# A change to a kernel

A Trainium2 kernel in raw Bass. Each change is traced through the code before it is run; then its result is given, and at the end why.

## The inputs

From the reference program:

~~~python
D_MODEL = 1024
BATCH = 1
SEQ = 256
DEPTH = 2
D_POOL = D_MODEL // 2
POOL_WINDOWS = (2, 4, 8, 16)
N_POOL_GROUPS = len(POOL_WINDOWS)
POOL_GROUP = D_POOL // N_POOL_GROUPS
D_ATTN = D_MODEL // 2
HEAD_DIM = 64
N_HEADS = D_ATTN // HEAD_DIM
DILATED_PATTERNS = ((128, 1), (512, 4), (2048, 16))
Q_BLOCK = 128
D_IN = D_POOL + 3 * D_ATTN
D_FF = 2816
N_EXPERTS = 8
TOP_K = 2
D_FF_EXPERT = 3584
EPS = 1e-6
N_DENSE = (DEPTH + 1) // 2
N_MOE = DEPTH // 2
D_MIX = D_MODEL
N_HEADS_A = 4
N_HEADS_B = 4
N_HEADS_C = D_MIX // HEAD_DIM - N_HEADS_A - N_HEADS_B
ROPE_DIM = HEAD_DIM // 4
ROPE_THETA = 500000.0
MOBA_BLOCK = 256
MOBA_TOPK = 3
DSA_TOPK = 256
IDX_HEADS = 8
IDX_DIM = 64
N_MOD = 9
RMS_EPS = 1e-6
NEG = -1e30
D_IN_2 = sum(SPLIT_SIZES)
_drawn_inputs = setup_inputs
def setup_inputs(seed=0):
    out = dict(first_inputs(seed))
    for name, value in second_inputs(seed + 1).items():
        if name != "x":
            out[name + "_2"] = value
    return out
def setup_inputs(seed=0):
    import zlib
    import numpy as np
    out = dict(_drawn_inputs(seed))
    spreads = {}
    factors = {'b_ada_2': 2.671, 'norm_g_2': 2.771, 'qk_g_2': 8.0, 'out_g_2': 4.263}
    for name, (base, spread) in spreads.items():
        noise = np.random.default_rng([zlib.crc32(name.encode()), seed]).standard_normal(out[name].shape)
        drawn = base * np.exp(spread * noise) if base else spread * noise
        out[name] = __import__('jax').numpy.asarray(drawn.astype(out[name].dtype))
    for name, factor in factors.items():
        out[name] = (out[name] * factor).astype(out[name].dtype)
    return out
~~~

## The kernel

This version passes the check below. Parts that the changes do not touch are left out, as marked.

~~~python
from contextlib import ExitStack
import concourse.bass as bass
import numpy as np
from concourse import mybir
P = 128
T = 256
D = 1024
KB = D // P
TT = T // P
D_FF = 2816
D_FFX = 3584
NE = 8
# ... lines 13 to 17 left out
HD = 64
N_MOD = 9
EPS = 1e-6
NEG = -1e30
# ... lines 22 to 32 left out
IN_COLS = IN1_V, IN2_V
QKV_DST = (4, 5, 8, 9, None, None, None, None, 6, 7, 10, 11)
# ... lines 35 to 41 stand in the diff
ADA_PER = 2 * MODB // 4
ADA_SLOTS = 4
ADA_FFN = (0, 2, 3, 4)
MOD_BATCH = {5: 1, 6: 2, 7: 2, 8: 3, 9: 4, 10: 4}
STREAM = [IN1, OUTP, FF, IN1, OUTP, NE * FX] + [FF, IN2, OUTP, FF] * 2
STARTS = [sum(STREAM[:i]) for i in range(len(STREAM) + 1)]
N_TILES = STARTS[-1]
IN_STAGE = (0, 3, 7, 11)
# ... lines 50 to 52 left out
HEAD_AT = {n: i for i, n in enumerate(HEADS)}
SECOND_AT = {n: i for i, n in enumerate(n for n in HEADS if HEADS[n] in FFN_STAGE)}
CAT_FIRST = 4
# ... lines 56 to 59 left out
SPLITS = [STARTS[i] - (STREAM[MOE_STAGE] if i > MOE_STAGE else 0) for i in range(len(STREAM) + 1)]
SPLIT_INPUTS = ["n0", "c0", "n1", "n2", "c1", "n5", "n6", "c2", "n7", "n8", "n9", "c3", "n10"]
# ... lines 62 to 70 stand in the diff
N_CONST = _at
VEC = {}
_at = 0
for _n, _w in (("norm_mix", 2 * KB), ("norm_ffn", 2 * KB), ("final", KB), ("cat_g", 2 * KB),
               ("norm_g", 6 * KB), ("out_g", 2 * KB), ("qk_g", 8), ("b_ada", 2 * MODB), ("eps", 1)):
    VEC[_n] = (_at, _w)
    _at += _w
N_VEC = _at
EPS_AT = VEC["eps"][0]
def build(nc, x_in, wstream, astream, crow, wpool, wrouter, vectors, consts, out):
    fp32 = mybir.dt.float32
# ... lines 82 to 86 left out
    with ctx:
        def sb(name, shape, dtype=fp32):
            return ctx.enter_context(nc.sbuf_tensor(name, shape, dtype))
        def sem(name):
            return ctx.enter_context(nc.semaphore(name))
# ... lines 92 to 95 left out
        hT = sb("hT", [P, KB, T])
# ... lines 97 to 99 left out
        sq = sb("sq", [P, KB, T])
        proj = sb("proj", [P, 21, T])
# ... lines 102 to 113 left out
        o_sq = sq[:, 0:2, :], proj[:, 6:8, :]
# ... lines 115 to 117 left out
        st_d = branch[:, 0:4 * 2 * (T + P)].rearrange("p (b i t) -> p b i t", b=4, i=2)
        st_a = [sm[:, :, :].rearrange("p k t -> p (k t)")[:, i * (T + P):(i + 1) * (T + P)] for i in range(2)]
        st_a += [spare[:, a:a + T + P] for a in (T + P, 4 * T)]
        norm_s = pT[:, 0:2, :, :].rearrange("p a k t -> p a (k t)")
# ... lines 122 to 130 left out
        zeros = branch[:, 0:D]
# ... lines 132 to 148 left out
        both = sb("both", [P, 3 * KB + 1])
# ... lines 150 to 152 left out
        vec = sb("vec", [P, N_VEC])
        wp = proj[:, 16:20, :].rearrange("p (g h) (i f) -> p (g h i) f", g=4, i=2)
        wr = sb("wr", [P, KB, NE])
        def C(name):
            a, w = CONST[name]
            return cst[:, a:a + w]
        def V(name, i=0, n=None):
            a, w = VEC[name]
            return vec[:, a + i:a + i + (n or 1)]
        ps = ctx.enter_context(nc.psum_tensor("ps", [P, 8, 512], fp32))
        Y = ps[:, 0:4, :].rearrange("p b (h t) -> p (b h) t", h=2)
        SS = ps[:, 6, :]
# ... lines 165 to 219 left out
        css_ready = sem("css_ready")
        o_squares = sem("o_squares")
        co_squares = sem("co_squares")
        cat_root = sem("cat_root")
        cat_ready = sem("cat_ready")
# ... lines 225 to 277 left out
        qsq_ready = sem("qsq_ready")
        qss_ready = sem("qss_ready")
# ... lines 280 to 286 stand in the diff
        ir_ready = sem("ir_ready")
        ir_used = sem("ir_used")
        zt_ready = sem("zt_ready")
        l_ready = sem("l_ready")
        sp_ready = sem("sp_ready")
        spm_ready = sem("spm_ready")
# ... lines 293 to 299 stand in the diff
        counts = {"dve": 0, "act": 0, "pool": 0}
        def after(engine, name, instruction):
# ... lines 302 to 366 left out
            return (2, 4)[h] if h < 2 else (1, 0, 2)[(h - 2) % 3]
        def after_bank(h):
# ... lines 369 to 376 stand in the diff
            if HEADS[n] in FFN_STAGE:
                return slice(half * D, (half + 1) * D)
# ... lines 379 to 382 left out
        def head_half(n, k):
            if HEADS[n] not in FFN_STAGE and n:
                return {0: 0, UP // COLS: 1}.get(k)
            return {0: 0, KB // 2: 1}.get(k)
        Y_COUNT = {}
        done = 0
        for stage in Y_STAGE:
# ... lines 390 to 398 left out
        def _(sp):
# ... lines 400 to 413 left out
            sp.dma_start(vec[:, :], vectors).then_inc(x_loaded, 16)
# ... lines 415 to 417 left out
            for dst, src in ((cst[:, :], consts), (wp[:, :, :], wpool), (wr[:, :, :], wrouter)):
                sp.dma_start(dst, src).then_inc(consts_loaded, 16)
# ... lines 420 to 436 left out
        def _(pool):
# ... lines 438 to 462 left out
            def windows(m):
# ... lines 464 to 467 left out
                for i, step in enumerate((1, 2, 4, 8)):
                    dst = win[i % 2]
# ... lines 470 to 472 left out
                    after(pool, "pool", nc.gpsimd.tensor_scalar(
                        sq[:, i, 16:T], dst[:, i, 32:16 + T], 0.5 / step, None, ALU.mult))
                    after(pool, "pool", nc.gpsimd.tensor_tensor(
                        sq[:, i, 0:16], dst[:, i, 16:32], C("invcnt")[:, i * 16:(i + 1) * 16], ALU.mult))
                    src = dst
                nc.gpsimd.tensor_tensor(sq[:, 0:4, :], sq[:, 0:4, :], upad[:, :, 16:16 + T],
                                        ALU.subtract).then_inc(d_ready, 1)
            def ropes(m):
                n = len(PAIRS) * (m - 2)
                for i, (b, w) in enumerate(PAIRS):
                    pool.wait_ge(rot_ready, n + i + 1)
                    nc.gpsimd.tensor_tensor(proj[:, b:b + w, :], proj[:, b:b + w, :],
                                            C("cos").unsqueeze(1).broadcast_to([P, w, T]), ALU.mult)\
# ... lines 486 to 501 stand in the diff
                for e in range(1, NE):
                    pool.dma_start(slot_rows[e * CAP:(e + 1) * CAP, :], zeros[0:CAP, :]).then_inc(zero_rows, 16)
                pool.dma_start(slot_out[(NE - 1) * CAP:NE * CAP, :], zeros[0:CAP, :]).then_inc(zero_rows, 16)
# ... lines 505 to 507 left out
            def token_rows():
# ... lines 509 to 518 left out
                for tt in range(TT):
                    for j in range(2):
                        nc.gpsimd.indirect_dma_start(
                            ytok[:, tt, j, :], None, slot_out[:, :],
                            bass.IndirectOffsetOnAxis(ap=slot_of[:, j, tt:tt + 1], axis=0)).then_inc(rows_back, 16)
# ... lines 524 to 558 left out
        def _(act):
# ... lines 560 to 572 left out
            def inverse_root(dst, log, squares, eps, scale=1.0):
                after(act, "act", nc.scalar.activation(log, squares, ACT.Ln, scale=scale, bias=eps))
                return nc.scalar.activation(dst, log, ACT.Exp, scale=-0.5)
            def norm(n):
# ... lines 577 to 584 left out
                for k in range(KB):
                    if n:
                        act.wait_ge(x_ready, KB * (n - 1 - (n == 5)) + k + 1)
                    nc.scalar.activation(sq[:, k, :], xT[:, k, :], ACT.Square,
                                         scale=both[:, KB + k:KB + k + 1] if n == 5 else D ** -0.5)\
# ... lines 590 to 597 left out
                inverse_root(norm_s[:, 1, :], norm_s[:, 0, :], SS[:, 0:T],
                             both[:, 3 * KB:3 * KB + 1] if n == 5 else V("eps")).then_inc(norm_root, 1)
# ... lines 600 to 610 left out
                elif n >= 5:
                    for k in range(KB):
# ... lines 613 to 619 left out
                        if n == 5:
                            nc.scalar.activation(hT[:, k, :], xT[:, k, :], ACT.Square).then_inc(final_sq, 1)
# ... lines 622 to 633 left out
            def split_input(name, src, ready, before):
                for k in range(KB):
                    act.wait_ge(ready, before + k + 1)
# ... lines 637 to 653 left out
            def hi_outproj(stage):
                for i in range(2, OUTP):
                    hi_tile(stage, i)
            def in_copies(m, first=0, end=None):
                stage = IN_STAGE[m]
                for n, (i, kind, at, last) in list(enumerate(UNITS[m // 2]))[first:end]:
# ... lines 660 to 666 left out
                    else:
                        if m < 2 and 4 <= at < 8:
                            dst, scale = upad[:, at - 4, 16:16 + T], 1.0
                        else:
                            isq = at in (0, 1, 8, 9) if m < 2 else (13 <= F_ORDER[at] < 17)
                            dst = proj[:, QKV_DST[at] if m < 2 else F_ORDER[at], :]
                            scale = HD ** -0.5 if isq else 1.0
                        nc.scalar.activation(dst, ps[:, bank, 0:T], ACT.Copy, scale=scale).then_inc(in_copied, 1)
                    if last:
                        if i + 2 < STREAM[stage]:
# ... lines 677 to 688 stand in the diff
                    act.wait_ge(il_ready, at + 1)
                    if at >= 8:
# ... lines 691 to 700 left out
            def copy_out(u, b):
                tt = u % 2
# ... lines 703 to 709 stand in the diff
            def copy_turned(u):
                act.wait_ge(pt_ready, u + 1)
                if u >= 8:
                    tt = u % 2
                    act.wait_ge(o_ready, u)
                    dst = pT[:, :, 0:tt + 1, :]
                    src = ps[:, 6:8, :].rearrange("p b (h k t) -> p (b h) k t", h=2, k=TT)[:, :, 0:tt + 1, :]
                elif u % 2 == 0:
                    dst = pT[:, :, u % 4 // 2, :]
                    src = ps[:, 2:4, :].rearrange("p b (h k t) -> p (b h) k t", h=2, k=TT)[:, :, 0, :]
                else:
                    dst = proj[:, 0:4, :].rearrange("p (a b) t -> p a b t", a=2) if u % 4 == 1 else \
                        proj[:, 4:12, :].rearrange("p (a b) t -> p a b t", a=2)[:, :, 0:2, :]
                    src = ps[:, 2:4, :].rearrange("p a (b t) -> p a b t", b=2)
                nc.scalar.activation(dst, src, ACT.Copy).then_inc(pt_copied, 1)
            def pair_squares(m, b):
                act.wait_ge(o_copied, 4 * m + b - 2)
                nc.scalar.activation(proj[:, 12:14, :] if b == 4 else sq[:, 0:2, :], cat[:, b:b + 2, :],
                                     ACT.Square).then_inc(csq_ready, 1)
            def pooled(m):
# ... lines 730 to 733 left out
                                         ACT.Copy).then_inc(z_copied, 1)
                act.wait_ge(z_copied, 2 * (m + 1))
# ... lines 736 to 755 stand in the diff
                    nc.scalar.activation(a_hi[:, k, :], cat[:, k, :], ACT.Copy).then_inc(ah_ready, 1)
            def cat_norm(m):
                second_root(m)
                cat_hi(m, range(CAT_FIRST, KB))
                hi_outproj(IN_STAGE[m] + 1)
            def mixer1(m):
                u, out = 4 * m, IN_STAGE[m] + 1
# ... lines 763 to 794 left out
            def log_term(m, h):
                n = 8 * (m - 2) + h
                act.wait_ge(zt_ready, n + 1)
                if n >= 4:
                    act.wait_ge(sp_ready, n - 3)
                z = ps[:, stick_bank(h), 0:T + P]
                term = st_l[n % 4]
                after(act, "act", nc.scalar.activation(term, z, ACT.Abs))
                after(act, "act", nc.scalar.activation(term, term, ACT.Exp, scale=-1.0))
                nc.scalar.activation(term, term, ACT.Ln, bias=1.0).then_inc(l_ready, 1)
            def stick_exp(m, h):
                g = 8 * (m - 2) + h
                act.wait_ge(arg_ready, g + 1)
                if g >= 4:
                    act.wait_ge(co_ready, g - 3)
                nc.scalar.activation(st_a[g % 4], st_d[:, g % 4, 1, :], ACT.Exp, scale=-1.0).then_inc(a_exp, 1)
# ... lines 811 to 817 stand in the diff
                in_copies(m, 0, 9)
                relus(m, range(4))
# ... lines 820 to 842 left out
                exps(u + 3)
                hi_half(out, 0, 1)
# ... lines 845 to 863 stand in the diff
                log_term(m, 7)
# ... lines 865 to 867 left out
                copy_sticks(m, 1)
# ... lines 869 to 878 stand in the diff
                def chunk(c, r=0, last=False):
# ... lines 880 to 1031 left out
        def _(dve):
# ... lines 1033 to 1040 left out
            def norm(n):
# ... lines 1042 to 1060 left out
                def scaled(k):
                    if n < 4:
                        g = V("norm_ffn" if n % 2 else "norm_mix", (n // 2) * KB + k)
                        nc.vector.scalar_tensor_tensor(hT[:, k, :], xT[:, k, :], g, norm_s[:, 1, :],
                                                       ALU.mult, ALU.mult).then_inc(h_ready, 1)
                    else:
                        by = both[:, 2 * KB + k:2 * KB + k + 1] if n == 5 else gs[:, n - 5, k:k + 1]
                        nc.vector.scalar_tensor_tensor(sq[:, k, :], xT[:, k, :], by, norm_s[:, 1, :],
                                                       ALU.mult, ALU.mult).then_inc(normed, 1)
                def rest(k):
                    dve.wait_ge(ah_ready, KB * e + k + 1)
                    if n >= 5:
                        dve.wait_ge(normed, KB * (n - 5) + k + 1)
                        at = s_at(k)
                        nc.vector.scalar_tensor_tensor(
                            a_lo[:, k, :], sq[:, k, :], mod[:, (n - 5) // 3, at:at + 1], a_hi[:, k, :],
                            ALU.add, ALU.subtract).then_inc(as_ready, 1)
# ... lines 1078 to 1110 left out
            def lo_tiles(stage, tiles):
                for i in tiles:
                    for h in range(2):
                        lo(stage, i, *tile_half(stage, i, h), 2 * (SPLITS[stage] + i) + h, h == 1)
# ... lines 1115 to 1140 left out
            def divided(u):
                nk, buf, at = P * (u % 2 + 1), sm2[u % 2], 16 * (u % 2)
                dve.wait_ge(exp_ready, 4 * (u + 1))
                after(dve, "dve", nc.vector.reciprocal(small[:, at + 8:at + 12], small[:, at + 4:at + 8]))
                nc.vector.tensor_tensor(buf[:, :, 0:nk], buf[:, :, 0:nk],
                                        small[:, at + 8:at + 12].unsqueeze(2).broadcast_to([P, 4, nk]), ALU.mult)\
                    .then_inc(p_ready, 1)
            def cat_scaled(m, p):
                k = p
                if m < 2:
# ... lines 1151 to 1158 stand in the diff
                k = p
                dve.wait_ge(ah_ready, KB * SPLIT_INPUTS.index(f"c{m}") + p + 1)
                dve.wait_ge(cat_ready, KB * m + p + 1)
                nc.vector.tensor_tensor(a_lo[:, k, :], cat[:, k, :], a_hi[:, k, :],
                                        ALU.subtract).then_inc(as_ready, 1)
            def cat_norm(m):
                first = CAT_FIRST
                if m < 2:
                    dve.wait_ge(cat_root, 2 * m + 2)
                cat_scaled(m, first)
                for p in range(first + 1, KB):
                    cat_scaled(m, p)
                    cat_rest(m, p - 1)
                cat_rest(m, KB - 1)
                lo_tiles(IN_STAGE[m] + 1, range(2, OUTP))
            def lo_outproj(m, j, h):
                stage = IN_STAGE[m] + 1
                lo(stage, j, h * TILE // 2, (h + 1) * TILE // 2, 2 * (SPLITS[stage] + j) + h, h == 1)
            def mixer1(m):
# ... lines 1178 to 1192 left out
                dve.wait_ge(cat_root, 2 * m + 1)
                for p in range(first):
                    cat_scaled(m, p)
                lo_outproj(m, 0, 1)
                divided(u + 3)
                for p in range(first):
                    cat_rest(m, p)
                for h in range(2):
                    lo_outproj(m, 1, h)
                cat_norm(m)
            def mixer2(m):
                l = m - 2
# ... lines 1205 to 1215 stand in the diff
                    dve.wait_ge(rot_ready, n + 1)
                    if n >= 2:
                        dve.wait_ge(rope_ready, n - 1)
                    term = rope_t[:, i % 2, 0:w, :]
                    after(dve, "dve", nc.vector.tensor_tensor(
                        term, ps[:, 7 - i % 2, 0:w * T].rearrange("p (b t) -> p b t", t=T),
                        C("sin").unsqueeze(1).broadcast_to([P, w, T]), ALU.mult))
                    dve.wait_ge(cos_ready, n + 1)
                    nc.vector.tensor_tensor(proj[:, b:b + w, :], proj[:, b:b + w, :], term, ALU.add)\
                        .then_inc(rope_ready, 1)
                def indexed(i):
# ... lines 1227 to 1234 left out
                    nc.vector.scalar_tensor_tensor(select[tt][:, 0:nk], relu_l[:, i % 8, 0:nk],
                                                   vtok[:, tt, i % 8:i % 8 + 1], so_far,
                                                   ALU.mult, ALU.add).then_inc(ir_used, 1)
# ... lines 1238 to 1242 left out
                def allowed(tt):
# ... lines 1244 to 1246 left out
                    after(dve, "dve", nc.vector.scalar_tensor_tensor(sc, sc, NEG, C(f"cmask{tt}"),
                                                                     ALU.add, ALU.add))
                def softplus(h):
                    n = 8 * l + h
                    dve.wait_ge(l_ready, n + 1)
                    if n >= 4:
                        dve.wait_ge(a_exp, n - 3)
                    z = ps[:, stick_bank(h), 0:T + P]
                    after(dve, "dve", nc.vector.scalar_tensor_tensor(
                        st_d[:, n % 4, 0, :], z, 0.0, st_l[n % 4], ALU.max, ALU.add))
                    nc.vector.tensor_tensor(st_d[:, n % 4, 1, :], st_d[:, n % 4, 0, :], z,
                                            ALU.subtract).then_inc(sp_ready, 1)
# ... lines 1259 to 1268 stand in the diff
                roped(1)
                roped(2)
                lo_tiles(stage, [4])
# ... lines 1272 to 1276 left out
                lo_tiles(stage, [5])
# ... lines 1278 to 1309 left out
                lo_outproj(m, 0, 0)
                divided(u + 3)
                lo_outproj(m, 0, 1)
# ... lines 1313 to 1317 left out
                exponent(4)
                cat_scaled(m, 0)
# ... lines 1320 to 1337 stand in the diff
                def ada_block(i, n_in, at):
                    dve.wait_ge(ada_in[i % ADA_SLOTS], n_in + 16 * (i // ADA_SLOTS + 1))
                    w = ada_w[:, i % ADA_SLOTS, :]
                    nc.vector.scalar_tensor_tensor(w, w, 1.0, silu_row, ALU.mult, ALU.mult,
                                                   accum_out=at).then_inc(ada_used, 1)
                def chunk(c, r=0, last=False, blocks=()):
# ... lines 1344 to 1372 left out
                    nc.vector.tensor_tensor(hid[:, b, :], sg[:, b, :], hid[:, b, :], ALU.mult).then_inc(hid_raw, 1)
# ... lines 1374 to 1402 left out
            def final_scaled(i):
                if i == 1:
                    dve.wait_ge(final_root, 1)
                if 1 <= i <= KB // 2:
                    for k in (2 * i - 2, 2 * i - 1):
                        nc.vector.scalar_tensor_tensor(xT[:, k, :], xT[:, k, :], V("final", k), norm_s[:, 0, :],
                                                       ALU.mult, ALU.mult).then_inc(x_ready, 1)
# ... lines 1410 to 1421 left out
            def moe_wide():
# ... lines 1423 to 1426 left out
                with nc.vector.Fori(0, NE) as e:
                    nc.vector.tensor_tensor(
                        diag.rearrange("p (t c) -> p t c", t=TT),
                        C("ident").unsqueeze(1).broadcast_to([P, TT, P]),
                        rt[:, 3, :, bass.ds(e, 1)].broadcast_to([P, TT, P]), ALU.mult).then_inc(diag_wide, 1)
# ... lines 1432 to 1447 left out
                    for b in range(4):
# ... lines 1449 to 1451 left out
                        nc.vector.tensor_tensor(x2, x2, ps[:, b, :].rearrange("p (h t) -> p h t", h=2),
                                                ALU.add).then_inc(y_added, 1)
# ... lines 1454 to 1461 left out
            def moe_fast():
# ... lines 1463 to 1466 left out
                def spot(e, tt):
                    nc.vector.tensor_scalar(gplace[:, tt, 0:CAP], C("slots"), rt[:, 1, tt, e:e + 1],
                                            rt[:, 3, tt, e:e + 1], ALU.is_equal, ALU.mult).then_inc(gplace_ready, 1)
                def mix(tt, j):
                    if j == 0:
                        dve.wait_ge(rows_back, 16 * 4)
                        nc.vector.tensor_scalar(ytok[:, tt, 0, :], ytok[:, tt, 0, :], rt[:, 9, tt, 0:1], None,
                                                ALU.mult).then_inc(scaled_row, 1)
                    else:
                        dve.wait_ge(scaled_row, tt + 1)
                        nc.vector.scalar_tensor_tensor(ytok[:, tt, 0, :], ytok[:, tt, 1, :], rt[:, 10, tt, 0:1],
                                                       ytok[:, tt, 0, :], ALU.mult, ALU.add).then_inc(mixed_ready, 1)
                def add(i, half, bank):
# ... lines 1480 to 1482 left out
                    nc.vector.tensor_tensor(x4, x4, ps[:, bank:bank + 2, :].rearrange("p b (h t) -> p (b h) t", h=2),
                                            ALU.add).then_inc(ys_added, 1)
                def expert(n_e, r, last=False):
                    for c in range(FX):
# ... lines 1487 to 1489 left out
                        nc.vector.tensor_tensor(hid[0:CAP, n % 2, 0:P], sg[0:CAP, n % 2, 0:P], ps[0:CAP, 4 + n % 2, P:2 * P],
                                                ALU.mult).then_inc(xmul_ready, 1)
# ... lines 1492 to 1537 left out
            def router():
# ... lines 1539 to 1562 left out
                nc.vector.tensor_tensor(lg, oh1, oh2, ALU.add).then_inc(mask_ready, 1)
# ... lines 1564 to 1603 left out
            def modulation(g):
# ... lines 1605 to 1608 left out
                for n in ((0,), (1, 2), (3,), (4, 5))[g]:
                    l, j = divmod(n, 3)
                    scale = mod[:, l, (3 * j + 1) * KB:(3 * j + 2) * KB]
                    nc.vector.scalar_tensor_tensor(gs[:, n, :], scale, 1.0, V("norm_g", n * KB, KB),
                                                   ALU.add, ALU.mult).then_inc(mod_step, 1)
                    nc.vector.tensor_scalar(hg[:, n, :], mod[:, l, (3 * j + 2) * KB:(3 * j + 3) * KB],
                                            1.0 if j == 1 else 0.5, None, ALU.mult).then_inc(mod_step, 1)
# ... lines 1616 to 1648 left out
        def _(pe):
            mm = nc.tensor.matmul
# ... lines 1651 to 1754 left out
            def between_units(m, n):
                l, u, before = m - 2, 4 * m, UNITS_BEFORE[m]
# ... lines 1757 to 1764 stand in the diff
                        pe.wait_ge(qk_ready, 8 * l + b + w)
                    else:
                        pe.wait_ge(in_copied, before + b - 8 + w)
                    if i >= 2:
# ... lines 1769 to 1782 stand in the diff
                    r = (j % 2) * HD
                    if i == 0:
# ... lines 1785 to 1787 left out
                    mm(ps[:, index_bank(i), 0:P * (tt + 1)], proj[r:r + HD, 8 + j // 2, tt * P:(tt + 1) * P],
                       proj[r:r + HD, 12, 0:P * (tt + 1)], start=True, stop=True).then_inc(il_ready, 1)
                if n == 20:
                    pe.wait_ge(qk_ready, 8 * (l + 1))
# ... lines 1792 to 1805 left out
                    values(u + 1, 1, IDX)
                    turned(u + 2, 0)
# ... lines 1808 to 1816 stand in the diff
                    k = p
                    wait_input(f"c{m}", p)
                    pe.wait_ge(split_ready, 2 * (SPLITS[stage] + i) + k // (KB // 2) + 1)
                    for b in range(i * FB, i * FB + FB):
                        at = k * COLS + (b - i * FB) * P
                        ins = mm3(Y[:, b, :], parts(stage, i, at, at + P),
                                  (a_hi[:, k, :], a_lo[:, k, :]), p == 0 and b % 2 == 0, p == KB - 1)
                        if p == KB - 1:
                            ins.then_inc(split_used if Y_COUNT[stage, b][0] else y_done, 1)
                if m < 2:
# ... lines 1827 to 1834 left out
                    blocks(0, 0)
                    blocks(0, 1)
                    values(u + 3, 1, 256)
                    sums(m, 2)
                    blocks(0, 2)
                    blocks(0, 3)
                    sums(m, 3)
                    for p in range(CAT_FIRST):
                        blocks(1, p)
# ... lines 1844 to 1858 stand in the diff
                        blocks(i, p)
                if m >= 2:
# ... lines 1861 to 1906 left out
            def sums(m, part):
                pe.wait_ge(csq_ready, 3 * m + max(part, 1))
                if part < 2:
                    ins = column_sums(SS[:, 0:T], sq[:, 2 * part:2 * part + 2, :], part == 0, part == 1)
                else:
                    ins = column_sums(ps[:, 7, 0:T], proj[:, 12:14, :] if part == 2 else sq[:, 0:2, :],
                                      part == 2, part == 3)
                if part % 2:
                    ins.then_inc(css_ready, 1)
            def column_sums(o, squares, start=True, stop=True):
# ... lines 1917 to 1949 stand in the diff
                if h < 4:
                    pe.wait_ge(in_copied, UNITS_BEFORE[m] + (25, 25, 26, 27)[h])
                else:
                    pe.wait_ge(sp_ready, 8 * l + h - 2)
                if h == 1:
                    pe.wait_ge(s_used, 4 * m + 4)
                z = ps[:, stick_bank(h), :]
                mm(z[:, 0:T], proj[r:r + HD, 17 + b, 0:P], proj[r:r + HD, 13 + b, :],
                   start=True, stop=True)
                mm(z[:, T:T + P], proj[r:r + HD, 17 + b, P:T], proj[r:r + HD, 13 + b, P:T],
                   start=True, stop=True).then_inc(zt_ready, 1)
            def tails(m, h):
                nn = 8 * (m - 2) + h
                if h == 0:
                    pe.wait_ge(s_used, 4 * m + 4)
                elif h == 1:
                    pe.wait_ge(pt_copied, 4 * m + 4)
                else:
                    pe.wait_ge(arg_ready, nn - 1)
                pe.wait_ge(spm_ready, nn + 1)
                a = ps[:, after_bank(h), :]
                spm = st_d[:, nn % 4, 0, :]
                mm(a[:, 0:T], C("after"), spm[:, 0:T], start=True, stop=False)
                mm(a[:, P:T], ones[:, :], spm[:, T:T + P], start=False, stop=True)
                mm(a[:, T:T + P], C("after"), spm[:, T:T + P], start=True, stop=True).then_inc(af_ready, 1)
            def weigh(m, h):
# ... lines 1976 to 1982 stand in the diff
                    pe.wait_ge(o_copied, 4 * m + 4)
                if h % 2 == 0 and b >= 2:
                    pe.wait_ge(co_copied, 4 * l + b - 1)
                o = ps[r:r + HD, weigh_bank(b), :]
                v0 = IDX + 512 + h * HD
                mm(o[:, 0:T], vtok[:, 0, v0:v0 + HD], st_a[nn % 4][:, 0:T], start=True, stop=False)
                mm(o[:, P:T], vtok[:, 1, v0:v0 + HD], st_a[nn % 4][:, T:T + P], start=False,
                   stop=True).then_inc(co_ready, 1)
# ... lines 1991 to 2021 stand in the diff
                base, stage = chunks_before(f), FFN_STAGE[f]
# ... lines 2023 to 2070 left out
            def router():
# ... lines 2072 to 2097 left out
                mm(ps[:, 7, 2 * NE:3 * NE], ones[:, :], m1, start=False, stop=True).then_inc(pos_ready, 1)
# ... lines 2099 to 2147 left out
            def moe_fast():
                def turn(n, r):
                    pe.wait_ge(xmul_ready, r * FX + (n + 3))
                    pe.wait_ge(xhid_lo, r * FX + (n + 2))
                    nc.tensor.transpose(ps[:, 6, 0:CAP], hid[0:CAP, n % 2, 0:P], C("ident")[0:CAP, 0:CAP]).then_inc(xturn_ready, 1)
# ... lines 2153 to 2271 left out
def _value_tiles(w):
    n = w.shape[1] // 256
    t = w.reshape(KB, P, n, 256).transpose(2, 1, 0, 3).reshape(n, P, 2 * D)
    return np.concatenate([t, np.zeros((n, P, TILE - 2 * D), np.float32)], axis=2)
def _ffn_tiles(wg, wu, wd):
    n = wg.shape[1] // P
    gu = np.stack([w.reshape(KB, P, n, P).transpose(2, 1, 0, 3) for w in (wg, wu)], axis=3)
    return np.concatenate([gu.reshape(n, P, 2 * D), wd.reshape(n, P, D)], axis=2)
def _col(v):
    return np.asarray(v).reshape(-1, P).T
def _constants():
    c = np.zeros((P, N_CONST), np.float32)
    def put(name, a):
        at, w = CONST[name]
        c[:, at:at + w] = a.reshape(P, w)
# ... lines 2287 to 2299 stand in the diff
            rot[h + a + 8, h + a] = -1.0
            rot[h + a, h + a + 8] = 1.0
    put("rot", rot)
    put("after", (i[:, None] > i[None, :]).astype(np.float32))
    for tt in range(TT):
        q = tt * P + i[:, None]
        k = np.arange(P * (tt + 1))[None, :]
        d = q - k
        put(f"cmask{tt}", np.where(d >= 0, 0.0, NEG))
# ... lines 2309 to 2316 stand in the diff
    for h in range(0, P, HD):
        for a in range(16):
            cos[h + a], sin[h + a] = np.cos(ang[:, a % 8]), np.sin(ang[:, a % 8])
    put("cos", cos)
    put("sin", sin)
    put("invcnt", np.broadcast_to(np.concatenate([1.0 / np.minimum(t[:16] + 1, w) for w in (2, 4, 8, 16)]),
                                  (P, 4 * 16)))
    put("iota", np.broadcast_to(np.arange(NE), (P, NE)))
    put("slots", np.broadcast_to(np.arange(CAP), (P, CAP)))
    return c
def kernel(**inputs):
# ... lines 2328 to 2332 left out
    def add(tiles):
# ... lines 2334 to 2346 left out
    for l in range(2):
# ... lines 2348 to 2350 left out
        blocks = np.split(np.concatenate([qa, ka, qb, kb, qi, ki, ki, qc, kc], axis=1), len(F_ORDER), axis=1)
        blocks = [blocks[b] for b in F_ORDER]
# ... lines 2353 to 2385 left out
~~~

## The check

Each version is built for the chip and then run in the instruction-level simulator with its race detector on. The run must end, and the outputs must be finite and agree with the reference within bounds. A version can fail by a data race, a semaphore race, a deadlock, NaN or inf, wrong values, a read of memory that it has not written, or a refusal by the build. The simulator fills memory that was never written with NaN and refuses most reads of bytes that still belong to an earlier tile.

## Change 1, to the kernel above

~~~diff
--- before.py
+++ after.py
@@ -35,7 +35,6 @@
 F_ORDER = (8, 9, 10, 11, 12, 0, 1, 2, 3, 4, 5, 6, 7, 13, 17, 14, 18, 15, 19, 16, 20)
 INDEX_JOBS = {8: range(4), 9: range(4, 8), 10: range(8, 12), 11: range(12, 16)}
 ROPE_JOBS = {4: (0,), 5: (1,), 6: (2,), 17: (3,), 18: (4,), 19: (5,), 20: (6,)}
-SPREAD_JOBS = {16: (0, 1), 17: (2, 3)}
 OUTP = -(-KB // FB)
 FF = D_FF // P
 FX = D_FFX // P
@@ -62,9 +61,9 @@
 Y_STAGE = (1, 2, 4, 5, 6, 8, 9, 10, 12, 13)
 CONST = {}
 _at = 0
-for _n, _w in (("ident", P), ("headsel", KB * 16), ("spread", KB * P), ("rot", P), ("after", P),
+for _n, _w in (("ident", P), ("headmean", P), ("rot", P), ("after", P),
                ("cmask0", P), ("cmask1", T),
-               ("lmult0", P), ("lmult1", T), ("strict", T + P), ("cos", T), ("sin", T),
+               ("lmult0", P), ("lmult1", T), ("strict", T + P), ("barred", T + P), ("cos", T), ("sin", T),
                ("invcnt", 4 * 16), ("iota", NE), ("slots", CAP)):
     CONST[_n] = (_at, _w)
     _at += _w
@@ -280,7 +279,8 @@
         qk_ready = sem("qk_ready")
         rot_ready = sem("rot_ready")
         root_ready = sem("root_ready")
-        spread_ready = sem("spread_ready")
+        o_sums = sem("o_sums")
+        o_rooted = sem("o_rooted")
         cos_ready = sem("cos_ready")
         rope_ready = sem("rope_ready")
         il_ready = sem("il_ready")
@@ -293,7 +293,7 @@
         af_ready = sem("af_ready")
         arg_ready = sem("arg_ready")
         a_exp = sem("a_exp")
-        a_ready = sem("a_ready")
+        barred_ready = sem("barred_ready")
         co_ready = sem("co_ready")
         co_copied = sem("co_copied")
         chain = {e: sem(f"chain_{e}") for e in ("dve", "act", "pool")}
@@ -369,8 +369,8 @@
             return (5, 7)[h % 2]
         def weigh_bank(pair):
             return (4, 3)[pair % 2]
-        def cat_bank(p):
-            return (6, 6, 5, 6)[p // 2]
+        def o_root_of(j):
+            return o_sq[j] if j < 2 else sq[:, j + 2:j + 3, :]
         def index_bank(i):
             return 4 + i % 4
         def head_part(n, half):
@@ -486,16 +486,12 @@
                         .then_inc(cos_ready, 1)
             def sticks(m):
                 n = 8 * (m - 2)
-                for h in range(10):
-                    if h < 8:
-                        pool.wait_ge(sp_ready, n + h + 1)
-                        nc.gpsimd.tensor_tensor(st_d[:, h % 4, 0, :], st_d[:, h % 4, 0, :],
-                                                C("strict"), ALU.mult).then_inc(spm_ready, 1)
-                    if h > 1:
-                        g = h - 2
-                        pool.wait_ge(a_exp, n + g + 1)
-                        nc.gpsimd.tensor_tensor(st_a[g % 4], st_a[g % 4],
-                                                C("strict"), ALU.mult).then_inc(a_ready, 1)
+                for h in range(8):
+                    pool.wait_ge(sp_ready, n + h + 1)
+                    nc.gpsimd.tensor_tensor(st_d[:, h % 4, 0, :], st_d[:, h % 4, 0, :],
+                                            C("strict"), ALU.mult).then_inc(spm_ready, 1)
+                    nc.gpsimd.tensor_tensor(st_d[:, h % 4, 1, :], st_d[:, h % 4, 1, :],
+                                            C("barred"), ALU.add).then_inc(barred_ready, 1)
             def zero_slots():
                 nc.gpsimd.memset(zeros, 0.0).then_inc(zero_set, 1)
                 pool.wait_ge(zero_set, 1)
@@ -677,12 +673,14 @@
                             hi_tile(stage, i + 2)
             def key_squares(m):
                 act.wait_ge(in_copied, UNITS_BEFORE[m] + 15)
-                nc.scalar.activation(hT[:, :, :], proj[:, 0:8, :], ACT.Square, scale=HD ** -0.5)\
+                nc.scalar.activation(hT[:, :, :], proj[:, 0:8, :], ACT.Square)\
                     .then_inc(qsq_ready, 1)
             def key_root(m):
-                act.wait_ge(qss_ready, m - 1)
-                inverse_root(norm_s[0:16, 1, :], norm_s[0:16, 0, :], SS[0:16, 0:T],
-                             vec[0:16, EPS_AT:EPS_AT + 1]).then_inc(root_ready, 1)
+                for g in range(2):
+                    dst = hT[:, 4 * g:4 * g + 4, :]
+                    act.wait_ge(qss_ready, 2 * (m - 2) + g + 1)
+                    inverse_root(dst, dst, ps[:, 4 + 2 * g:6 + 2 * g, :].rearrange("p b (h t) -> p (b h) t", h=2),
+                                 V("eps")).then_inc(root_ready, 1)
             def relus(m, jobs):
                 for i in jobs:
                     nk, at = P * (i // 8 + 1), 16 * (m - 2) + i
@@ -703,7 +701,7 @@
                 act.wait_ge(o_ready, u + 1)
                 o = ps[:, 4 + u % 2 if u < 8 else 3, 0:T].rearrange("p (b t) -> p b t", b=2)
                 if u >= 8:
-                    nc.scalar.activation(o_sq[b // 2][:, :, tt * P:(tt + 1) * P], o, ACT.Square, scale=HD ** -0.5)\
+                    nc.scalar.activation(o_sq[b // 2][:, :, tt * P:(tt + 1) * P], o, ACT.Square)\
                         .then_inc(o_squares, 1)
                 nc.scalar.activation(cat[:, b:b + 2, tt * P:(tt + 1) * P], o, ACT.Copy)\
                     .then_inc(o_copied, 1)
@@ -736,20 +734,15 @@
                 nc.scalar.activation(sq[:, 0:4, :], cat[:, 0:4, :], ACT.Square).then_inc(csq_ready, 1)
             def first_root(m):
                 act.wait_ge(css_ready, 2 * m + 1)
-                if m < 2:
-                    inverse_root(proj[:, 14, :], proj[:, 14, :], SS[:, 0:T], V("eps"), 1.0 / 512)\
-                        .then_inc(cat_root, 1)
-                else:
-                    inverse_root(sq[0:16, 2, :], sq[0:16, 2, :], SS[0:16, 0:T], vec[0:16, EPS_AT:EPS_AT + 1])\
-                        .then_inc(root_ready, 1)
+                inverse_root(proj[:, 14, :], proj[:, 14, :], SS[:, 0:T], V("eps"), 1.0 / 512).then_inc(cat_root, 1)
             def second_root(m):
                 act.wait_ge(css_ready, 2 * m + 2)
-                if m < 2:
-                    inverse_root(proj[:, 15, :], proj[:, 15, :], ps[:, 7, 0:T], V("eps"), 1.0 / 512)\
-                        .then_inc(cat_root, 1)
-                else:
-                    inverse_root(sq[0:16, 3, :], sq[0:16, 3, :], ps[0:16, 7, 0:T], vec[0:16, EPS_AT:EPS_AT + 1])\
-                        .then_inc(root_ready, 1)
+                inverse_root(proj[:, 15, :], proj[:, 15, :], ps[:, 7, 0:T], V("eps"), 1.0 / 512).then_inc(cat_root, 1)
+            def o_root(m, j):
+                dst = o_root_of(j)
+                act.wait_ge(o_sums, 6 * (m - 2) + j + 1)
+                inverse_root(dst, dst, ps[:, 6, 0:dst.shape[1] * T].rearrange("p (b t) -> p b t", t=T), V("eps"))\
+                    .then_inc(o_rooted, 1)
             def cat_hi(m, part):
                 for k in part:
                     act.wait_ge(cat_ready, KB * m + k + 1)
@@ -811,7 +804,7 @@
             def copy_sticks(m, pair):
                 act.wait_ge(co_ready, 8 * (m - 2) + 2 * pair + 2)
                 o = ps[:, weigh_bank(pair), 0:T]
-                nc.scalar.activation(sq[:, 4 + pair, :], o, ACT.Square, scale=HD ** -0.5).then_inc(co_squares, 1)
+                nc.scalar.activation(sq[:, 4 + pair, :], o, ACT.Square).then_inc(co_squares, 1)
                 nc.scalar.activation(cat[:, 4 + pair, :], o, ACT.Copy).then_inc(co_copied, 1)
             def mixer2(m):
                 u, out = 4 * m, IN_STAGE[m] + 1
@@ -845,19 +838,20 @@
                 in_copies(m, 25, 26)
                 copy_out(u + 2, 2)
                 log_term(m, 0)
+                log_term(m, 1)
                 in_copies(m, 26, 27)
                 copy_turned(u + 3)
-                log_term(m, 1)
+                log_term(m, 2)
                 copy_out(u + 3, 2)
-                log_term(m, 2)
                 stick_exp(m, 0)
                 log_term(m, 3)
                 stick_exp(m, 1)
                 log_term(m, 4)
                 stick_exp(m, 2)
-                first_root(m)
+                o_root(m, 0)
                 log_term(m, 5)
                 stick_exp(m, 3)
+                o_root(m, 1)
                 log_term(m, 6)
                 stick_exp(m, 4)
                 copy_sticks(m, 0)
@@ -869,10 +863,15 @@
                 cat_hi(m, range(2))
                 stick_exp(m, 7)
                 cat_hi(m, range(2, 4))
+                o_root(m, 2)
+                copy_sticks(m, 2)
                 hi_half(out, 1, 1)
-                copy_sticks(m, 2)
                 copy_sticks(m, 3)
-                cat_norm(m)
+                for j in range(3, 6):
+                    o_root(m, j)
+                    cat_hi(m, [j + 1])
+                cat_hi(m, [7])
+                hi_outproj(out)
             def ffn(f, n):
                 base, stage = chunks_before(f), FFN_STAGE[f]
                 q0, i0 = SPLITS[stage], STARTS[stage]
@@ -1151,8 +1150,9 @@
                     g, by = V("cat_g", m * KB + k), proj[:, 14 + k // 4, :]
                 else:
                     g = V("out_g", (m - 2) * KB + k)
-                    by = ps[:, cat_bank(p), (k % 2) * T:(k % 2 + 1) * T]
-                    dve.wait_ge(spread_ready, KB * (m - 2) + KB // 2 + p // 2 + 1)
+                    j = k // 2 if k < 4 else k - 2
+                    by = o_root_of(j)[:, k % 2 if k < 4 else 0, :]
+                    dve.wait_ge(o_rooted, 6 * (m - 2) + j + 1)
                 nc.vector.scalar_tensor_tensor(cat[:, k, :], cat[:, k, :], g, by,
                                                ALU.mult, ALU.mult).then_inc(cat_ready, 1)
             def cat_rest(m, p):
@@ -1205,11 +1205,10 @@
                 tiles = STREAM[IN_STAGE[m]]
                 def qk_scaled(blocks):
                     for b in blocks:
-                        dve.wait_ge(spread_ready, KB * l + b // 2 + 1)
+                        dve.wait_ge(root_ready, 2 * l + b // 4 + 1)
                         nc.vector.scalar_tensor_tensor(proj[:, b, :], proj[:, b, :],
                                                        qkg[:, 4 * l + b // 2:4 * l + b // 2 + 1],
-                                                       ps[:, 4 + b // 2 % 2, (b % 2) * T:(b % 2 + 1) * T],
-                                                       ALU.mult, ALU.mult).then_inc(qk_ready, 1)
+                                                       hT[:, b, :], ALU.mult, ALU.mult).then_inc(qk_ready, 1)
                 def roped(i):
                     b, w = PAIRS[i]
                     n = len(PAIRS) * l + i
@@ -1259,10 +1258,10 @@
                 def exponent(h):
                     g = 8 * l + h
                     dve.wait_ge(af_ready, g + 1)
-                    dve.wait_ge(sp_ready, g + 1)
+                    dve.wait_ge(barred_ready, g + 1)
                     nc.vector.tensor_tensor(st_d[:, g % 4, 1, :], st_d[:, g % 4, 1, :],
                                             ps[:, after_bank(h), 0:T + P], ALU.add).then_inc(arg_ready, 1)
-                stage, u = IN_STAGE[m], 4 * m
+                stage, out, u = IN_STAGE[m], IN_STAGE[m] + 1, 4 * m
                 lo_tiles(stage, [2])
                 roped(0)
                 lo_tiles(stage, [3])
@@ -1320,18 +1319,21 @@
                 cat_scaled(m, 1)
                 softplus(6)
                 exponent(5)
+                cat_scaled(m, 2)
+                cat_scaled(m, 3)
                 softplus(7)
                 exponent(6)
-                cat_scaled(m, 2)
-                cat_scaled(m, 3)
                 exponent(7)
-                for k in range(2):
+                for k in range(4):
                     cat_rest(m, k)
                 lo_outproj(m, 1, 0)
-                for k in range(2, 4):
+                cat_scaled(m, 4)
+                lo_outproj(m, 1, 1)
+                cat_rest(m, 4)
+                for k in range(5, KB):
+                    cat_scaled(m, k)
                     cat_rest(m, k)
-                lo_outproj(m, 1, 1)
-                cat_norm(m)
+                lo_tiles(out, range(2, OUTP))
             def ffn(f, n):
                 base, stage = chunks_before(f), FFN_STAGE[f]
                 q0, i0 = SPLITS[stage], STARTS[stage]
@@ -1757,8 +1759,14 @@
                 if n == 15:
                     pe.wait_ge(qsq_ready, l + 1)
                     pe.wait_ge(ir_ready, 16 * (l + 1))
-                    head_sums(qss_ready, SS, [(b, hT[:, b, :]) for b in range(KB)])
+                    for b in range(KB):
+                        ins = mm(ps[:, 4 + b // 2, (b % 2) * T:(b % 2 + 1) * T], C("headmean"), hT[:, b, :],
+                                 start=True, stop=True)
+                        if b % 4 == 3:
+                            ins.then_inc(qss_ready, 1)
                 for j in ROPE_JOBS.get(n, ()):
+                    if j == 3:
+                        pe.wait_ge(root_ready, 2 * (l + 1))
                     b, w = PAIRS[j]
                     i = len(PAIRS) * l + j
                     if b < KB:
@@ -1769,14 +1777,6 @@
                         pe.wait_ge(rope_ready, i - 1)
                     mm(ps[:, 7 - j % 2, 0:w * T], C("rot"), proj[:, b:b + w, :], start=True, stop=True)\
                         .then_inc(rot_ready, 1)
-                for p in SPREAD_JOBS.get(n, ()):
-                    pe.wait_ge(root_ready, 3 * l + 1)
-                    if p >= 2:
-                        pe.wait_ge(qk_ready, 8 * l + 2 * p - 2)
-                    for b in (2 * p, 2 * p + 1):
-                        ins = mm(ps[:, 4 + p % 2, (b % 2) * T:(b % 2 + 1) * T], C("spread")[0:16, b * P:(b + 1) * P],
-                                 norm_s[0:16, 1, :], start=True, stop=True)
-                    ins.then_inc(spread_ready, 1)
                 for i in INDEX_JOBS.get(n, ()):
                     at = 16 * l + i
                     tt, j = divmod(i, 8)
@@ -1808,9 +1808,10 @@
                 if n == 25:
                     values(u + 2, 0, IDX + 256)
                     logits(m, 0)
+                    logits(m, 1)
                 if n == 26:
                     turned(u + 3, 1)
-                    logits(m, 1)
+                    logits(m, 2)
             def outproj1(m):
                 stage, u = IN_STAGE[m] + 1, 4 * m
                 def blocks(i, p):
@@ -1844,15 +1845,12 @@
                 else:
                     pe.wait_ge(sp_ready, 8 * (m - 1))
                     blocks(0, 0)
+                    o_sum(m, 4)
                     blocks(0, 1)
-                    cat_sums(m, 1)
                     blocks(0, 2)
+                    o_sum(m, 5)
                     blocks(0, 3)
-                    blocks(1, 0)
-                    blocks(1, 1)
-                    cat_spread(m, 2)
-                    cat_spread(m, 3)
-                    for p in range(2, CAT_FIRST):
+                    for p in range(CAT_FIRST):
                         blocks(1, p)
                 for i in range(2):
                     for p in range(CAT_FIRST, KB):
@@ -1917,33 +1915,23 @@
                 for b in range(2):
                     ins = mm(o, ones[:, :], squares[:, b, :], start=start and b == 0, stop=stop and b == 1)
                 return ins
-            def cat_sums(m, g):
+            def o_sum(m, j):
                 l = m - 2
-                if g == 0:
+                if j == 0:
                     pe.wait_ge(pt_copied, 4 * m + 4)
-                    pe.wait_ge(o_squares, 4 * (l + 1))
-                    head_sums(css_ready, SS, [(b, o_sq[b // 2][:, b % 2, :]) for b in range(4)])
                 else:
-                    pe.wait_ge(arg_ready, 8 * (l + 1))
-                    pe.wait_ge(co_squares, 4 * (l + 1))
-                    head_sums(css_ready, ps[:, 7, :], [(b, sq[:, b, :]) for b in range(4, 8)])
-            def cat_spread(m, j):
-                l = m - 2
-                pe.wait_ge(root_ready, 3 * l + j // 2 + 2)
-                if j in (1, 3):
-                    pe.wait_ge(cat_ready, KB * m + 2 * j)
-                for k in (2 * j, 2 * j + 1):
-                    ins = mm(ps[:, cat_bank(k), (k % 2) * T:(k % 2 + 1) * T],
-                             C("spread")[0:16, k * P:(k + 1) * P], sq[0:16, 2 + j // 2, :], start=True, stop=True)
-                ins.then_inc(spread_ready, 1)
+                    pe.wait_ge(o_rooted, 6 * l + j)
+                if j < 2:
+                    pe.wait_ge(o_squares, 4 * l + 2 * j + 2)
+                else:
+                    pe.wait_ge(co_squares, 4 * l + j - 1)
+                squares = o_root_of(j)
+                for b in range(squares.shape[1]):
+                    ins = mm(ps[:, 6, b * T:(b + 1) * T], C("headmean"), squares[:, b, :], start=True, stop=True)
+                ins.then_inc(o_sums, 1)
             def mixer1(m, n):
                 inproj(m, n)
                 outproj1(m)
-            def head_sums(ready, o, squares):
-                for i, (b, sq_b) in enumerate(squares):
-                    ins = mm(o[0:16, 0:T], C("headsel")[:, b * 16:(b + 1) * 16], sq_b,
-                             start=i == 0, stop=i == len(squares) - 1)
-                ins.then_inc(ready, 1)
             def logits(m, h):
                 l = m - 2
                 r, b = (h % 2) * HD, h // 2
@@ -1976,7 +1964,7 @@
                 l = m - 2
                 nn = 8 * l + h
                 r, b = (h % 2) * HD, h // 2
-                pe.wait_ge(a_ready, nn + 1)
+                pe.wait_ge(a_exp, nn + 1)
                 if h == 0:
                     pe.wait_ge(sp_ready, 8 * l + 2)
                 if h == 2:
@@ -1991,31 +1979,31 @@
             def mixer2(m, n):
                 u = 4 * m
                 inproj(m, n)
-                logits(m, 2)
+                tails(m, 0)
                 values(u + 3, 1, IDX + 256)
                 logits(m, 3)
-                tails(m, 0)
+                tails(m, 1)
                 logits(m, 4)
-                tails(m, 1)
-                cat_sums(m, 0)
-                logits(m, 5)
                 tails(m, 2)
                 weigh(m, 0)
-                logits(m, 6)
+                o_sum(m, 0)
+                logits(m, 5)
                 tails(m, 3)
                 weigh(m, 1)
-                cat_spread(m, 0)
-                logits(m, 7)
+                o_sum(m, 1)
+                logits(m, 6)
                 tails(m, 4)
                 weigh(m, 2)
+                logits(m, 7)
                 tails(m, 5)
                 weigh(m, 3)
-                cat_spread(m, 1)
                 tails(m, 6)
                 weigh(m, 4)
                 tails(m, 7)
                 weigh(m, 5)
+                o_sum(m, 2)
                 weigh(m, 6)
+                o_sum(m, 3)
                 weigh(m, 7)
                 outproj1(m)
             def ffn(f, n, norm_n):
@@ -2287,13 +2275,7 @@
     i = np.arange(P)
     t = np.arange(T)
     put("ident", np.eye(P))
-    sel = np.zeros((P, KB, 16))
-    for b in range(KB):
-        sel[i, b, 2 * b + i // HD] = 1.0
-    put("headsel", sel)
-    spread = np.zeros((P, KB, P))
-    spread[0:16] = sel.transpose(2, 1, 0)
-    put("spread", spread)
+    put("headmean", np.where(i[:, None] // HD == i[None, :] // HD, 1.0 / HD, 0.0))
     rot = np.zeros((P, P))
     for h in range(0, P, HD):
         for a in range(8):
@@ -2309,8 +2291,9 @@
         many = sum(((d >= 0) & (d <= w) & (d % s == 0)).astype(np.float32)
                    for w, s in ((128, 1), (512, 4), (2048, 16)))
         put(f"lmult{tt}", np.where(many > 0, np.log(np.maximum(many, 1.0)), NEG))
-    put("strict", np.concatenate([(i[:, None] < t[None, :]), (P + i[:, None] < t[None, P:])], axis=1)
-        .astype(np.float32))
+    strict = np.concatenate([(i[:, None] < t[None, :]), (P + i[:, None] < t[None, P:])], axis=1)
+    put("strict", strict.astype(np.float32))
+    put("barred", np.where(strict, 0.0, -NEG))
     inv = np.float32(500000.0) ** (-np.arange(0, 16, 2, dtype=np.float32) / np.float32(16))
     ang = t.astype(np.float32)[:, None] * inv.astype(np.float32)[None, :]
     cos, sin = np.ones((P, T), np.float32), np.zeros((P, T), np.float32)
~~~

### Trace

1. The diff, hunk by hunk.
- `SPREAD_JOBS` goes. In `CONST`, `headsel` (128) and `spread` (1024) go; `headmean` (128) and `barred` (384) come.
- Semaphores: `spread_ready` and `a_ready` go; `o_sums`, `o_rooted`, `barred_ready` come. `cat_bank` becomes `o_root_of`.
- Pool `sticks`: the multiply of `st_a` becomes an add on `st_d[...,1,:]`.
- Act: `key_squares` and `key_root` work on hT with banks 4-7; `copy_out` and `copy_sticks` drop their scale; `o_root` uses bank 6; `mixer2` is reordered.
- DVE: `cat_scaled` and `qk_scaled` change operands and waits, `exponent` changes a wait; the tail is reordered.
- PE: n=15 sums, a j==3 wait, spreads removed, `logits` 1 and 2 moved earlier, `o_sum` added, `weigh` waits `a_exp`, order changed.
- Host constants follow.

2. Constants. The cst width changes by -1152+128+384 = -640 floats, so space shrinks. `headmean` is 1/64 inside each 64-row head block, so a matmul gives the head mean, already spread over all 128 partitions. That replaces both the squares' scale HD**-0.5 and the spread matmul. The `strict` arrays have widths 256 and 128, so `barred` is [128,384], equal to T+P.

3. Key sums. Block b writes bank 4+b//2, half b%2: b=0 in bank 4, b=3 in bank 5, b=7 in bank 7. Each is one 256-column matmul with start and stop. Starting the second half clears the bank's bits, not its data, and neither half accumulates. Are banks 4-7 free? `ir_ready` 16(l+1) means that all 16 relus have read `index_bank` 4..7. Rope jobs 0-2 in banks 7, 6, 7 feed the index operands proj 8-12, so they lie ahead of the index matmuls. The wait lines at 1785-1787 are left out.

4. Key root. `qss_ready` rises at b=3 and b=7. Act waits 2(m-2)+g+1, giving 1, 2 for m=2 and 3, 4 for m=3. Act reads banks 4,5 while PE may write 6,7: different banks. Overwriting hT 0:4 follows the matmuls that read it, since matmuls complete in order. Log and Exp in place are separated by `after`. Shapes are [P,4,256] on both sides.

5. `qk_scaled` waits `root_ready` 2l+b//4+1; block 0 needs 1, block 7 of l=1 needs 4. `root_ready` now rises twice a layer, once for each group in `key_root`; `first_root` and `second_root` no longer serve m>=2. DVE reads hT, proj and a pointer, all SBUF.

6. Rope jobs 3-6 write banks 6, 7, 6, 7. Can job 3 hit Act's read of bank 6? `if j == 3: pe.wait_ge(root_ready, 2 * (l + 1))` covers both groups, and later scores in 4,5 follow on the same queue. Whether another name aliases hT after n=15 is in left-out lines.

7. Moved logits. h=1 uses bank 4 and waits `s_used` 4m+4. On Act, `exps(u + 3)` stands before `in_copies(m, 25, 26)`, so those scores are issued earlier. h=2 uses bank 1 and waits `in_copied` +26, as before. Act's `log_term(m, 1)` before `in_copies(m, 26, 27)` needs only the n=25 logits. `log_term(m, 2)` follows `copy_turned(u + 3)`, while PE issues `turned(u + 3, 1)` before `logits(m, 2)`: no cycle. `st_l` is written earlier than before, and its definition is left out.

8. Pool. For h=0, `sp_ready` 1 leads to the spm multiply on half 0, then the barred add on half 1. `exponent(0)` waits `barred_ready` 1, which orders that add and, through it, the softplus. Softplus(4) rewrites slot 0 after `a_exp` 1, which follows exponent(0), hence tails(0) and both Pool writes. `stick_exp` computes exp(-(1e30+...)) = 0 at barred places, finite throughout. `weigh` can therefore take `a_exp` directly; `co_ready` guards reuse of `st_a`.

9. `o_sum` operands. j=0 is sq[:,0:2], j=1 is proj[:,6:8], j=2..5 is sq 4..7. `copy_out` fills the first two, with `o_squares` 4l+2 and 4l+4; `copy_sticks` fills the rest, with `co_squares` 4l+1..4l+4. Bank 6 is free of `turned` by `pt_copied` 4m+4. Each later sum waits `o_rooted` 6l+j, so Act's preceding read is complete. `cat_scaled` k=0,1 uses j=0; k=2,3 uses j=1; k=4..7 uses j=2..5, each waiting 6l+j+1. Indices and counts agree.

10. Does the stick pipeline cycle? Tails(0) needs softplus(0) from log term 0, before values(u+3). Tails(1) gives exponent(1); tails(2) needs `arg_ready` 1. Weigh(0), then o_sum(0), which Act meets as `o_root(m, 0)` after stick_exp 2, itself fed by tails(2). Log term 5 then meets logits(5); stick_exp 3 meets tails(3); `o_root(m, 1)` meets o_sum(1) after weigh(1), which needs `a_exp` 2. Logits(6) needs softplus(3), logits(7) needs softplus(4); log terms 6 and 7 follow. Each wait points at earlier work, though DVE's early order is partly left out.

11. End of the pipeline. DVE runs cat 2 and 3 after exponent(5), needing `o_rooted` 6l+2, already done by Act before log term 6. Tails(7) gives exponent(7), then stick_exp 7. o_sum(2) follows weigh(5). o_root(2) is after `cat_hi` 2..3, needing cat 3. o_sum(3) waits o_root(2); weigh(7) then serves `copy_sticks(m, 3)`.

12. Outproj. blocks(0,0) needs hi and rest of c0; DVE does rest after exponent(7). o_sum(4) waits `o_rooted` 6l+4, from o_root(3). Act's `cat_hi` 4 needs cat_scaled(4), which needs only o_root(2) and lo_outproj(1,0). Then o_root(4) meets o_sum(4), and o_root(5) meets o_sum(5) after blocks(0,2). Hi parts arrive in order 4,5,6,7. Tile 2's hi and lo come after input 7 on both engines, so tile 0 can be released.

13. The removed `cat_sums(m, 1)` carried `arg_ready` 8(l+1), protecting bank 7. No outproj block or `o_sum` writes bank 7 now. Output blocks use banks 0-3: stick reads there are closed by `sp_ready` 8(m-1). With bank 3 last, inputs to c7 imply both weighted copies. SS in bank 6 is reused only after squares that follow the last root.

14. The printed lines yield no fault. The riskiest new access is the key sums over banks 4-7 with rope job 3 behind them, closed by the `root_ready` wait at j==3. What remains is the unprinted aliasing of hT and `st_l`. The forecast is that it passes.

Verdict before the run: it passes the check (chance of passing: 77 in 100).

### Result

The version passed the check. It also gave the right result on a Trainium2 chip.

## Why change 1 passed

A near version failed with a data race:

~~~text
PsumBankConflict: PSUM bank conflict (core 0): PE WRITE(ps) and the earlier Activation READ(ps) both use PSUM bank 6, partitions 0-31, and nothing orders them: the earlier instruction is Activation instruction #1750 and engine PE is only synchronized with Activation instructions through #1749.
Prior Instruction I-6199 : ACT Activation wait:S[qss_ready]>=2 out=[dt.float32@hT_set+1024:[[2048, 128], [1, 1024]]] in=[dt.float32@ps_set+3072:[[4096, 128], [1, 1024]], dt.float32@vec_set+272:[[273, 128], [1, 1]], 1, 0] func=ActivationFunctionType.Ln  update:S[chain_act]++1
[cut]
~~~

From that version to this one:

~~~diff
--- before.py
+++ after.py
@@ -1766,4 +1766,6 @@
                             ins.then_inc(qss_ready, 1)
                 for j in ROPE_JOBS.get(n, ()):
+                    if j == 3:
+                        pe.wait_ge(root_ready, 2 * (l + 1))
                     b, w = PAIRS[j]
                     i = len(PAIRS) * l + j
~~~

The easiest place to break is PSUM bank 6 after the key sums. PE now writes head means into banks 4 to 7, and Act's `key_root` reads them as `ps[:, 4 + 2 * g:6 + 2 * g, :]`, so g=1 reads banks 6 and 7. Rope job 3 writes `ps[:, 7 - j % 2, 0:w * T]`, which is bank 6.

In the older code, the spreads at n=16 waited on `root_ready` before rope job 3 at n=17. That wait went with `SPREAD_JOBS`. Its replacement is `pe.wait_ge(root_ready, 2 * (l + 1))`, which counts both groups of the layer.

The near version lacks only that wait. Its message names Act's Ln with `qss_ready` >=2, reading at `ps_set+3072`, six banks of 512 floats in, against a PE write to bank 6. The PE instruction is not named; it is likely rope job 3. PE was ordered only through Act #1749, likely the g=0 Exp, as `qk_ready` for a block below 4 implies only the first root; `PAIRS` is not printed.

The rule is in the message and in the Trainium skill's PSUM page: different engines' accesses to one bank and quadrant must be ordered. The page says the hardware does not arbitrate them.

The trace in hindsight. The forecast was right. Step 6 decided it: it asked whether job 3 can hit Act's read of bank 6 and closed that with the `root_ready` wait, the very line the near version lacks. Step 3's placing of rope jobs 0-2 ahead of the index matmuls rests on unprinted `PAIRS`, step 13's "bank 3 last" on unprinted `FB`, and step 10's early DVE order on left-out lines. The pass leaves no failure in this run from the doubts over hT and `st_l` aliasing, and the chip result was right too; neither shows the unprinted lines.

To carry over. When a change removes matmuls that carried a wait and spreads a result over more PSUM banks, check that the next writer of each bank waits for the last group's read, since a count satisfied by the first group does not order it.
